# A change to a kernel

A Trainium2 kernel in raw Bass. Each change is traced through the code before it is run; then its result is given, and at the end why.

## The inputs

From the reference program:

~~~python
D_MODEL = 1024
BATCH = 1
SEQ = 256
DEPTH = 1
D_MIX = D_MODEL
GLA_HEADS = 4
GLA_HEAD_V = (D_MIX // 2) // GLA_HEADS
GLA_HEAD_K = GLA_HEAD_V // 2
GLA_GATE_RANK = 16
GLA_GATE_TAU = 16.0
GLA_CHUNK = 64
MOBA_HEADS = 4
MOBA_HEAD_DIM = (D_MIX - GLA_HEADS * GLA_HEAD_V) // MOBA_HEADS
MOBA_BLOCK = 256
MOBA_TOPK = 3
MOBA_QUERY_GROUP = 8
ROPE_THETA = 10000.0
D_FF = -(-8 * D_MODEL // (3 * 256)) * 256
EPS = 1e-6
GLA_QK = GLA_HEADS * GLA_HEAD_K
GLA_V = GLA_HEADS * GLA_HEAD_V
MOBA_W = MOBA_HEADS * MOBA_HEAD_DIM
IN_SIZES = (GLA_QK, GLA_QK, GLA_V, GLA_V, GLA_GATE_RANK, MOBA_W, MOBA_W, MOBA_W)
IN_OFFSETS = tuple(int(o) for o in np.cumsum((0,) + IN_SIZES))
D_IN_PROJ = IN_OFFSETS[-1]
kernel_name = "hymba_gla_moba_hybrid_block"
_drawn_inputs = setup_inputs
def setup_inputs(seed: int = 0) -> dict:
    key = jax.random.key(seed)
    ks = jax.random.split(key, 16)
    f32 = jnp.float32
    nrm = lambda k, shape, fan: jax.random.normal(k, shape, f32) * (fan ** -0.5)
    gain = lambda k, shape: 1.0 + 0.02 * jax.random.normal(k, shape, f32)
    x = jax.random.normal(ks[0], (BATCH, SEQ, D_MODEL), f32)
    offsets = jax.random.randint(ks[1], (BATCH, 1), 0, 1024, dtype=jnp.int32)
    positions = (offsets + jnp.arange(SEQ, dtype=jnp.int32)[None, :]).astype(jnp.int32)
    return {
        "x": x,
        "positions": positions,
        "norm1_gain": gain(ks[2], (DEPTH, D_MODEL)),
        "w_in": nrm(ks[3], (DEPTH, D_MODEL, D_IN_PROJ), D_MODEL),
        "w_gate_up": nrm(ks[4], (DEPTH, GLA_GATE_RANK, GLA_QK), GLA_GATE_RANK),
        "b_gate": 0.1 * jax.random.normal(ks[5], (DEPTH, GLA_QK), f32),
        "gla_out_gain": gain(ks[6], (DEPTH, GLA_HEAD_V)),
        "moba_out_gain": gain(ks[7], (DEPTH, MOBA_HEAD_DIM)),
        "w_out": nrm(ks[8], (DEPTH, D_MIX, D_MODEL), D_MIX),
        "norm2_gain": gain(ks[9], (DEPTH, D_MODEL)),
        "w_ffn_gate": nrm(ks[10], (DEPTH, D_MODEL, D_FF), D_MODEL),
        "w_ffn_up": nrm(ks[11], (DEPTH, D_MODEL, D_FF), D_MODEL),
        "w_ffn_down": nrm(ks[12], (DEPTH, D_FF, D_MODEL), D_FF),
        "final_norm_gain": gain(ks[13], (D_MODEL,)),
    }
def setup_inputs(seed=0):
    import zlib
    import numpy as np
    out = dict(_drawn_inputs(seed))
    spreads = {}
    factors = {'b_gate': 3.565,
     'gla_out_gain': 7.518,
     'moba_out_gain': 4.533,
     'norm2_gain': 4.757,
     'final_norm_gain': 2.75}
    for name, (base, spread) in spreads.items():
        noise = np.random.default_rng([zlib.crc32(name.encode()), seed]).standard_normal(out[name].shape)
        drawn = base * np.exp(spread * noise) if base else spread * noise
        out[name] = __import__('jax').numpy.asarray(drawn.astype(out[name].dtype))
    for name, factor in factors.items():
        out[name] = (out[name] * factor).astype(out[name].dtype)
    return out
~~~

## The kernel

This version passes the check below. Parts that the changes do not touch are left out, as marked.

~~~python
from contextlib import ExitStack
import numpy as np
import concourse.bass as bass
from concourse import mybir
P = 128
SEQ, D = 256, 1024
T = SEQ // P
KC = D // P
HEADS = 4
DV = 128
DK = 64
PAIRS = HEADS // 2
CHUNK = 64
CHUNKS = SEQ // CHUNK
RANK = 16
TAU = 16.0
QK = HEADS * DK
W = HEADS * DV
HALF = DV // 2
D_FF = 2816
EPS = 1e-6
ROPE_THETA = 10000.0
GQK, GV, GR, LOW, MQ, MK, MV = np.cumsum([0, 2 * QK, W, W, RANK, W, W]).tolist()
BLOCKS = (GQK, MQ, MK, MV, GV, GR)
FF = 256
PHASES = D_FF // FF
UNIT = 2048
RAW, RING = 3, 6
IN_UNITS, OUT_UNITS = 2 * len(BLOCKS), 4
PHASE0 = IN_UNITS + OUT_UNITS
UNITS = PHASE0 + 3 * PHASES
LOOPED = (PHASES - 3) // 2
LOW_COPIES = [P, KC, P // (2 * RANK), RANK]
SCALE = float(DV) ** -0.5
GATE_UP_BANKS = ((0, 3), (2, 3))
MASKED = -3.0e38
PI_BELOW = float(np.nextafter(np.float32(np.pi), np.float32(0)))
MAGIC = 1.5 * 2.0 ** 23
NORM1_ROW, NORM2_ROW, GLA_ROW, MOBA_ROW, GAIN_ROWS = 0, KC, 2 * KC, 2 * KC + 1, 2 * KC + 2
TWO_PI_BITS, TWO_PI_SCALE = 0x6487ED5110B4611A62633145C, 96
def two_pi_parts(n):
    rest, parts = TWO_PI_BITS, []
    for _ in range(n):
        grain = 1 << max(rest.bit_length() - 12, 0)
        part = rest // grain * grain
        parts.append(float(part) / 2.0 ** TWO_PI_SCALE)
        rest -= part
    return parts
def phase_unit(j):
    return PHASE0 + 3 * j - (1 if j else 0)
def fill(u):
    return u // RAW + (1 if u % RAW else 0)
def build_block(nc, x, positions, norm1_gain, w_in, w_gate_up, b_gate, gla_out_gain, moba_out_gain,
                w_out, norm2_gain, w_ffn_gate, w_ffn_up, w_ffn_down, final_norm_gain, inv_freq, out):
    f32, f32r, i32 = mybir.dt.float32, mybir.dt.float32r, mybir.dt.int32
    ALU = mybir.AluOpType
    ACT = mybir.ActivationFunctionType
    AX = mybir.AxisListType
    with ExitStack() as ctx:
        def sb(name, shape, dt=f32):
            return ctx.enter_context(nc.sbuf_tensor(name, [P, *shape], dt))
        def sem(name):
            return ctx.enter_context(nc.semaphore(name))
        acc = ctx.enter_context(nc.psum_tensor("acc", [P, 4, 512], f32))
        aux = ctx.enter_context(nc.psum_tensor("aux", [P, 4, 512], f32))
# ... lines 66 to 68 left out
        x_sb = sb("x_sb", [T, D])
        aT_hi = sb("aT_hi", [KC, SEQ], f32r)
        aT_lo = sb("aT_lo", [KC, SEQ], f32r)
# ... lines 72 to 94 left out
        rstd = sb("rstd", [3, T])
# ... lines 96 to 120 left out
        gain_f = reuse_a[:, :]
# ... lines 122 to 131 left out
        out_sb = reuse_e[:, :].rearrange("p (t n) -> p t n", t=T)
# ... lines 133 to 140 left out
        silu_r = reuse_f[:, 0:1024].rearrange("p (t h v) -> p t h v", t=T, h=HEADS)
# ... lines 142 to 173 left out
        unit_used = sem("unit_used")
# ... lines 175 to 180 left out
        tile0_in_psum = sem("tile0_in_psum")
# ... lines 182 to 212 left out
        silu_r_ready = sem("silu_r_ready")
        heads_ready = sem("heads_ready")
        headsT_in_psum = sem("headsT_in_psum")
        headsT_hi_ready = sem("headsT_hi_ready")
        headsT_lo_ready = sem("headsT_lo_ready")
        mixed_in_psum = sem("mixed_in_psum")
        x2_ready = sem("x2_ready")
        x2T_in_psum = sem("x2T_in_psum")
# ... lines 221 to 229 left out
        x3_ready = sem("x3_ready")
# ... lines 231 to 234 left out
        def _(sp):
            for t in range(T):
                sp.dma_start(x_sb[:, t, :], x[0, t * P:(t + 1) * P, :]).then_inc(x_loaded[t], 16)
            def load_unit(slot, parts):
                for dst, src in parts:
                    sp.dma_start(dst, src).then_inc(raw_loaded[slot], 16)
            def rows_unit(slot, w, row, n_rows, col, width):
                buf = raw[:, slot, :].rearrange("p (k n) -> p k n", k=n_rows)
                half = n_rows // 2
                load_unit(slot, [(buf[:, h * half:(h + 1) * half, :],
                                  w[row + h * half * P:row + (h + 1) * half * P, col:col + width]
                                  .rearrange("(k p) n -> p k n", p=P)) for h in range(2)])
            def gate_up_unit(slot, j, h):
                buf = raw[:, slot, :].rearrange("p (k w n) -> p k w n", k=4, w=2)
                rows = slice(4 * P * h, 4 * P * (h + 1))
                load_unit(slot, [(buf[:, :, g, :], w[0, rows, bass.ds(j * FF, FF)].rearrange("(k p) n -> p k n", p=P))
                                 for g, w in enumerate((w_ffn_gate, w_ffn_up))])
            def down_unit(slot, j):
                buf = raw[:, slot, :].rearrange("p (k n) -> p k n", k=2)
                load_unit(slot, [(buf[:, k, :], w_ffn_down[0, bass.ds(j * FF + k * P, P), :]) for k in range(2)])
            def raw_free(u):
                if isinstance(u, int) and u == RAW:
                    sp.wait_ge(first_lo_ready, 4)
                else:
                    sp.wait_ge(lo_ready, u - RAW)
# ... lines 260 to 266 left out
            for row, n_rows, src in ((NORM2_ROW, KC, norm2_gain.rearrange("l (k p) -> (l k) p", p=P)),
                                     (GLA_ROW, 1, gla_out_gain), (MOBA_ROW, 1, moba_out_gain)):
                sp.dma_start(other_rows[row - KC:row - KC + n_rows, :], src).then_inc(rows_loaded, 16)
            for n in range(2):
                sp.dma_start(w_up[n * RANK:(n + 1) * RANK, :], w_gate_up[0]).then_inc(up_loaded, 16)
# ... lines 272 to 279 left out
            def ffn_units(j, u, slot, with_down=True):
                for h in range(2):
                    raw_free(u + h)
                    gate_up_unit((slot + h) % RAW, j, h)
                if with_down:
                    raw_free(u + 2)
                    down_unit((slot + 2) % RAW, j - 1)
# ... lines 287 to 303 left out
        def _(pool):
            n_seq = [0]
            def then(ins):
                n_seq[0] += 1
                ins.then_inc(pool_seq, 1)
                pool.wait_ge(pool_seq, n_seq[0])
# ... lines 310 to 338 left out
            def wide_rstd(norm, t):
                pool.wait_ge(ss_ready, norm * T + t + 1)
                then(nc.gpsimd.tensor_scalar(ms[:, norm, t:t + 1], ss[:, norm, t:t + 1], 1.0 / D, EPS, ALU.mult, ALU.add))
                nc.gpsimd.tensor_tensor(rstd[:, norm, t:t + 1], ms[:, norm, t:t + 1], minus_half[:, 0:1],
                                        ALU.pow).then_inc(rstd_ready, 1)
# ... lines 344 to 350 left out
            for group in range(2):
                pool.wait_ge(ms_h_ready, group + 1)
                nc.gpsimd.tensor_tensor(rstd_h[:, group, :], ms_h[:, group, :], minus_half[:, :],
                                        ALU.pow).then_inc(rstd_h_ready, 1)
# ... lines 355 to 363 left out
        def _(pe):
            def product(dst, k, t, right_hi, right_lo, first, last, left_hi=aT_hi, left_lo=aT_lo):
                tok = slice(t * P, (t + 1) * P)
                nc.tensor.matmul(dst, left_hi[:, k, tok], right_hi, start=first, stop=False)
                nc.tensor.matmul(dst, left_hi[:, k, tok], right_lo, start=False, stop=False)
                return nc.tensor.matmul(dst, left_lo[:, k, tok], right_hi, start=False, stop=last)
            def unit_ready(u):
                pe.wait_ge(hi_ready, u)
                pe.wait_ge(lo_ready, u)
            def weights(slot, width, k, lo=0, hi=None):
                hi = width if hi is None else hi
                return (w_hi[:, slot, k * width + lo:k * width + hi], w_lo[:, slot, k * width + lo:k * width + hi])
            pe.wait_ge(ident_built, 1)
            pe.wait_ge(norm1_loaded, 16)
            nc.tensor.transpose(acc[:, 3, NORM1_ROW:NORM1_ROW + KC], gain_rows[0:KC, :],
                                ident[0:KC, 0:KC]).then_inc(gains_in_psum, 1)
            def warm_up(n):
                for _ in range(n):
                    nc.tensor.transpose(acc[:, 2, 0:P], ident[:, :], ident[:, :])
# ... lines 383 to 392 left out
            def first_unit():
                for k in range(4):
                    pe.wait_ge(xT_hi_ready, k + 1)
                    pe.wait_ge(xT_lo_ready, k + 1)
                    pe.wait_ge(first_hi_ready, k + 1)
                    pe.wait_ge(first_lo_ready, k + 1)
                    for t in range(T):
                        last = product(acc[:, t, :], k, t, *weights(0, 512, k), k == 0, False)
                last.then_inc(unit_used, 1)
            def other_gains():
                pe.wait_ge(gains_ready, 1)
                pe.wait_ge(rows_loaded, 48)
                nc.tensor.transpose(acc[:, 3, 0:GAIN_ROWS - KC], other_rows[0:GAIN_ROWS - KC, :],
                                    ident[0:GAIN_ROWS - KC, 0:GAIN_ROWS - KC]).then_inc(gains_in_psum, 1)
            def gate_low():
                pe.wait_ge(low_hi_ready, 1)
                pe.wait_ge(low_lo_ready, 1)
                pe.wait_ge(xT_hi_ready, KC)
                pe.wait_ge(xT_lo_ready, KC)
                for k in range(KC):
                    left = w_hi[:, RING - 1, k * P:(k + 1) * P]
                    nc.tensor.matmul(acc[:, 2, 0:SEQ], left, aT_hi[:, k, :], start=k == 0, stop=False)
                    last = nc.tensor.matmul(acc[:, 2, 0:SEQ], left, aT_lo[:, k, :], start=False, stop=k == KC - 1)
                last.then_inc(low_in_psum, 1)
            def in_unit(u, midway=()):
                b, h = u // 2, u % 2
                unit_ready(u)
# ... lines 420 to 424 left out
                for t in range(T):
# ... lines 426 to 428 left out
                    if h == 1 and t == 0:
                        last.then_inc(tile0_in_psum, 1)
                    if t == 0:
                        for step in midway:
                            step()
                last.then_inc(unit_used, 1)
            def transposes(bank, blocks):
                for n, src in enumerate(blocks):
                    last = nc.tensor.transpose(aux[:, bank, n * P:(n + 1) * P], src, ident[:, :])
                return last
            def logits():
                pe.wait_ge(lowT_ready, 1)
                pe.wait_ge(up_loaded, 32)
                for t in range(T):
                    last = nc.tensor.matmul(aux[:, 1, t * QK:(t + 1) * QK], lowT[0:2 * RANK, t * P:(t + 1) * P],
                                            w_up[0:2 * RANK, :], start=True, stop=True)
                last.then_inc(logits_in_psum, 1)
            def cumulate():
                pe.wait_ge(log_a_ready, 1)
                pe.wait_ge(consts_built, 1)
                for t in range(T):
                    nc.tensor.matmul(aux[:, 2, t * QK:(t + 1) * QK], tri_cum[:, :], log_a[:, t, :], start=True, stop=True)
                    nc.tensor.matmul(aux[:, 3, t * QK:(t + 1) * QK], tri_rest[:, :], log_a[:, t, :], start=True, stop=True)
                    for pair in range(PAIRS):
                        c = pair * CHUNKS + 2 * t
                        last = nc.tensor.matmul(aux[:, 0, c:c + 2], log_a[:, t, pair * P:(pair + 1) * P],
                                                chunk_ind[:, :], start=True, stop=True)
                last.then_inc(cum_in_psum, 1)
            def gla_transposed():
                pe.wait_ge(gla_ops_ready, 2)
                for bank, src in ((1, q_dec), (2, k_inv)):
                    transposes(bank, [src[:, t, pair * P:(pair + 1) * P] for pair in range(PAIRS)
                                      for t in range(T)]).then_inc(glaT_in_psum, 1)
            def moba_transposed(which):
                pe.wait_ge(rotated, which + 1)
                if which == 1:
                    pe.wait_ge(mT_by_act, 1)
                    pe.wait_ge(mT_by_dve, 1)
                for n, bank in enumerate((3, 0)):
                    transposes(bank, [m_rot[:, which, t, h, :] for h in (2 * n, 2 * n + 1)
                                      for t in range(T)]).then_inc(mT_in_psum, 1)
            def gla_scores():
                pe.wait_ge(glaT_by_act, 2)
                pe.wait_ge(glaT_by_dve, 1)
                for t, bank in ((0, 1), (1, 2)):
                    tok = slice(t * P, (t + 1) * P)
                    for pair in range(PAIRS):
                        last = nc.tensor.matmul(aux[:, bank, pair * SEQ:(pair + 1) * SEQ], kiT[:, pair, tok],
                                                qdT[:, pair, :, tok], start=True, stop=True)
                    last.then_inc(a_in_psum, 1)
            def moba_scores():
                pe.wait_ge(mT_by_act, 2)
                pe.wait_ge(mT_by_dve, 2)
# ... lines 482 to 486 left out
                for h in range(HEADS):
                    last = nc.tensor.matmul(aux[:, 2 + h // 2, (h % 2) * SEQ:(h % 2 + 1) * SEQ], mT[:, 0, h, P:SEQ],
                                            mT[:, 1, h, :], start=True, stop=True)
                    if h % 2:
                        last.then_inc(scores_in_psum, 1)
            def probs_transposed():
                pe.wait_ge(probs_ready, 2)
                for bank, (s, k) in enumerate(((s_0, 0), (s_1, 0), (s_1, P))):
                    transposes(bank, [s[:, h, k:k + P] for h in range(HEADS)]).then_inc(probT_in_psum, 1)
            def moba_outputs():
                pe.wait_ge(probT_by_act, 2)
                pe.wait_ge(probT_by_dve, 1)
                pe.wait_ge(block_ready, 8)
                for t, bank in ((0, 3), (1, 0)):
                    for h in range(HEADS):
                        for k in range(t + 1):
                            last = nc.tensor.matmul(aux[:, bank, h * DV:(h + 1) * DV], probT[:, t + k, h, :],
                                                    mv[:, k, h * DV:(h + 1) * DV], start=k == 0, stop=k == t)
                    last.then_inc(moba_in_psum, 1)
            def gla_updates():
                pe.wait_ge(block_ready, 10)
                pe.wait_ge(gla_ops_ready, 3)
                for c in range(CHUNKS - 1):
                    t, rows = c // 2, slice((c % 2) * CHUNK, (c % 2 + 1) * CHUNK)
                    for h in range(HEADS):
                        pair, half = h // 2, slice((h % 2) * DK, (h % 2 + 1) * DK)
                        col = (c // 2) * PAIRS * DV + pair * DV
                        last = nc.tensor.matmul(aux[half, 1 + c % 2, col:col + DV],
                                                k_end[rows, t, h * DK:(h + 1) * DK], gv[rows, t, h * DV:(h + 1) * DV],
                                                start=True, stop=True)
                last.then_inc(update_in_psum, 1)
            def gla_outputs():
                pe.wait_ge(a_ready, 2)
                pe.wait_ge(states_ready, 1)
                for t in range(T):
# ... lines 522 to 529 left out
                                                    state[:, c - 1, pair, :], start=False, stop=True,
                                                    skip_group_check=True)
                    last.then_inc(gla_in_psum, 1)
            def heads_transposed(group, banks):
                for t, bank in enumerate(banks):
                    n = 2 * group + t
                    pe.wait_ge(heads_ready, n + 1)
                    o = (o_moba, o_gla)[group]
                    transposes(bank, [o[:, t, h, :] for h in range(HEADS)]).then_inc(headsT_in_psum, 1)
            def out_product(t, group, n):
                for k in range(4):
                    u = IN_UNITS + 2 * group + k // 2
                    last = product(acc[:, 2 * t + n, :], (KC // 2, 0)[group] + k, t,
                                   *weights(u % RING, D, k % 2, 512 * n, 512 * n + 512),
                                   group == 0 and k == 0, group == 1 and k == 3)
                    if t == 1 and n == 1 and k % 2:
                        last.then_inc(unit_used, 1)
                if group == 1 and not (t == 1 and n == 1):
                    last.then_inc(mixed_in_psum, 1)
            def x2_transposed(t, banks):
                for n, bank in enumerate(banks):
                    pe.wait_ge(x2_ready, 2 * t + n + 1)
                    transposes(bank, [x_sb[:, t, k * P:(k + 1) * P] for k in range(4 * n, 4 * n + 4)]).then_inc(x2T_in_psum, 1)
            def gate_up(slot, h, t, parity):
                for k in range(4):
                    last = product(aux[:, GATE_UP_BANKS[parity][t], :], 4 * h + k, t, *weights(slot, 512, k),
                                   h == 0 and k == 0, h == 1 and k == 3)
                if t == 1:
                    last.then_inc(unit_used, 1)
                elif h == 1:
                    last.then_inc(gu_in_psum, 1)
            def hidden_transposed(j):
                pe.wait_ge(hidden_ready, j * 2)
                if not isinstance(j, int) or j > 1:
                    pe.wait_ge(hiddenT_hi_ready, j - 1)
                    pe.wait_ge(hiddenT_lo_ready, j - 1)
                transposes(1, [hidden[:, t, k * P:(k + 1) * P] for k in range(2)
                               for t in range(T)]).then_inc(hiddenT_in_psum, 1)
            def down(slot, j, tiles=range(T), first=False, last=False):
                pe.wait_ge(hiddenT_hi_ready, j)
                pe.wait_ge(hiddenT_lo_ready, j)
                hi, lo = (aT_hi, aT_lo) if last else (pT_hi, pT_lo)
                for t in tiles:
                    for n in range(2):
                        for k in range(2):
                            ins = product(acc[:, 2 * t + n, :], k, t, *weights(slot, D, k, 512 * n, 512 * n + 512),
                                          first and k == 0, last and k == 1, hi, lo)
                        if last:
                            ins.then_inc(down_in_psum, 1)
                if not last and tiles[-1] == T - 1:
                    ins.then_inc(unit_used, 1)
            def gate_up_phase(j, u, slot, parity):
                unit_ready(u)
                gate_up(slot % RING, 0, 0, parity)
                hidden_transposed(j)
                gate_up(slot % RING, 0, 1, parity)
                unit_ready(u + 1)
                for t in range(T):
                    gate_up((slot + 1) % RING, 1, t, parity)
            def ffn_phase(j, u, slot, parity, first=False):
                gate_up_phase(j, u, slot, parity)
                unit_ready(u + 2)
                down((slot + 2) % RING, j, first=first)
            midway = {3: [cumulate], 6: [gla_scores], 7: [lambda: moba_transposed(1)], 9: [probs_transposed],
                      10: [gla_updates], 11: [gla_outputs]}
            after = {0: [gate_low, other_gains], 1: [logits], 4: [gla_transposed],
                     5: [lambda: moba_transposed(0)], 7: [moba_scores], 9: [moba_outputs],
                     11: [lambda: heads_transposed(0, (3, 0))]}
            for u in range(IN_UNITS):
                if u == 0:
                    first_unit()
                else:
                    in_unit(u, midway.get(u, ()))
                for step in after.get(u, ()):
                    step()
            for t in range(T):
                pe.wait_ge(headsT_hi_ready, t + 1)
                pe.wait_ge(headsT_lo_ready, t + 1)
                pe.wait_ge(block_ready, 10) if t == 0 else pe.wait_ge(silu_r_ready, 2)
                for n in range(2):
                    if t == 0 and n == 0:
                        unit_ready(IN_UNITS + 1)
                    out_product(t, 0, n)
            heads_transposed(1, (1, 2))
            unit_ready(IN_UNITS + 3)
            for t in range(T):
                pe.wait_ge(headsT_hi_ready, 2 + t + 1)
                pe.wait_ge(headsT_lo_ready, 2 + t + 1)
                for n in range(2):
                    out_product(t, 1, n)
                    if t == 1 and n == 0:
                        x2_transposed(0, (0, 3))
            for t in range(T):
                pe.wait_ge(x2T_hi_ready, (t + 1) * KC)
                pe.wait_ge(x2T_lo_ready, (t + 1) * KC)
                for h in range(2):
                    unit_ready(PHASE0 + h)
                    gate_up((PHASE0 + h) % RING, h, t, 0)
                    if t == 0 and h == 0:
                        x2_transposed(1, (1, 2))
            ffn_phase(1, phase_unit(1), phase_unit(1), 1, first=True)
            with pe.Fori(0, LOOPED) as i:
                for a in range(2):
                    ffn_phase(i * 2 + (2 + a), i * 6 + phase_unit(2 + a), phase_unit(2 + a), a)
            j, u = PHASES - 1, phase_unit(PHASES - 1)
            gate_up_phase(j, u, u, j % 2)
            unit_ready(u + 2)
            down((u + 2) % RING, j, tiles=(0,))
            hidden_transposed(PHASES)
            down((u + 2) % RING, j, tiles=(1,))
            unit_ready(UNITS - 1)
            down((UNITS - 1) % RING, PHASES, last=True)
        @block.scalar
        def _(act):
            n_seq = [0]
            def then(ins):
                n_seq[0] += 1
                ins.then_inc(act_seq, 1)
                act.wait_ge(act_seq, n_seq[0])
            act.dma_start(gain_rows[0:KC, :], norm1_gain.rearrange("l (k p) -> (l k) p", p=P)).then_inc(norm1_loaded, 16)
            nc.scalar.preload_act_table(ACT.Exp)
            def split_as(slot, fill, used=None):
                act.wait_ge(raw_loaded[slot % RAW], fill * 32)
                if used is not None:
                    act.wait_ge(unit_used, used)
                nc.scalar.copy(w_hi[:, slot % RING, :], raw[:, slot % RAW, :]).then_inc(hi_ready, 1)
            def split(u):
                split_as(u, fill(u), u - RING + 1 if u >= RING else None)
            def sum_squares(norm, t):
                nc.scalar.activation((reuse_c[:, 0:D], reuse_f[:, 0:D])[t] if norm == 0 else reuse_f[:, t * D:(t + 1) * D],
                                     x_sb[:, t, :], ACT.Square, accum_out=ss[:, norm, t:t + 1]).then_inc(ss_ready, 1)
            def take_block(b, dst):
                for t in range(T):
                    if t == 0:
                        act.wait_ge(tile0_in_psum, b + 1)
                    else:
                        act.wait_ge(unit_used, 2 * b + 2)
                    act.wait_ge(rstd_ready, t + 1)
                    nc.scalar.activation(dst[:, t], acc[:, 2 * (b % 2) + t, :], ACT.Copy,
                                         scale=rstd[:, 0, t:t + 1]).then_inc(block_ready, 1)
            def take_xT(chunks):
                for k in chunks:
                    act.wait_ge(xT_in_psum, k // 2 + 1)
                    nc.scalar.mul(aT_hi[:, k, :], aux[:, k // 2, (k % 2) * SEQ:(k % 2 + 1) * SEQ],
                                  gains[:, NORM1_ROW + k:NORM1_ROW + k + 1]).then_inc(xT_hi_ready, 1)
            def split_first(half):
                act.wait_ge(first_loaded[half], 16)
                for k in (2 * half, 2 * half + 1):
                    nc.scalar.copy(w_hi[:, 0, k * 512:(k + 1) * 512], raw[:, 0, k * 512:(k + 1) * 512]).then_inc(first_hi_ready, 1)
# ... lines 679 to 711 left out
            nc.scalar.activation(cos_t[:, :, :], sin_arg.rearrange("p (t d) -> p t d", t=T), ACT.Sin,
                                 bias=half_pi[:, :], scale=-1.0).then_inc(sin_ready, 1)
            nc.scalar.preload_act_table(ACT.Exp)
            split(7)
# ... lines 716 to 740 left out
            nc.scalar.preload_act_table(ACT.Silu)
            split(13)
            for b in range(2):
                act.wait_ge(probT_in_psum, b + 1)
                nc.scalar.copy(probT[:, b, :, :], aux[:, b, :].rearrange("p (h q) -> p h q", h=HEADS)).then_inc(probT_by_act, 1)
            split(14)
            take_block(4, gv)
            for t, bank in ((0, 3), (1, 0)):
                act.wait_ge(moba_in_psum, t + 1)
                nc.scalar.activation(squares[:, t * W:(t + 1) * W], aux[:, bank, :], ACT.Square).then_inc(sq_ready, 1)
            split(15)
            split(16)
            for t in range(T):
                if t == 0:
                    act.wait_ge(tile0_in_psum, len(BLOCKS))
                else:
                    act.wait_ge(unit_used, IN_UNITS)
                nc.scalar.activation(silu_r[:, t, :, :], acc[:, 2 + t, :].rearrange("p (h v) -> p h v", h=HEADS), ACT.Silu,
                                     scale=rstd[:, 0, t:t + 1]).then_inc(silu_r_ready, 1)
            def take_headsT(group, banks):
                row = (MOBA_ROW, GLA_ROW)[group]
                base = (HEADS, 0)[group]
                for t, bank in enumerate(banks):
                    act.wait_ge(headsT_in_psum, 2 * group + t + 1)
                    nc.scalar.mul(aT_hi[:, base:base + HEADS, t * P:(t + 1) * P],
                                  aux[:, bank, :].rearrange("p (h q) -> p h q", h=HEADS),
                                  gains[:, row:row + 1]).then_inc(headsT_hi_ready, 1)
            take_headsT(0, (3, 0))
            act.wait_ge(ms_h_ready, 1)
            for t in range(T):
                act.wait_ge(gla_in_psum, t + 1)
                nc.scalar.activation(squares[:, t * W:(t + 1) * W], aux[:, 1 + t, :], ACT.Square).then_inc(sq_ready, 1)
            split(17)
            take_headsT(1, (1, 2))
            def take_x2T(t, banks):
                for k in range(KC):
                    act.wait_ge(x2T_in_psum, 2 * t + k // 4 + 1)
                    nc.scalar.mul(aT_hi[:, k, t * P:(t + 1) * P], aux[:, banks[k // 4], (k % 4) * P:(k % 4 + 1) * P],
                                  gains[:, NORM2_ROW + k:NORM2_ROW + k + 1]).then_inc(x2T_hi_ready, 1)
            def take_gate(j, u, parity):
                for t in range(T):
                    if t == 0:
                        act.wait_ge(gu_in_psum, j + 1)
                    else:
                        act.wait_ge(unit_used, u + 2)
                    if isinstance(j, int):
                        act.wait_ge(rstd_ready, T + t + 1)
                    nc.scalar.activation(silu_g[:, t, :], aux[:, GATE_UP_BANKS[parity][t], 0:FF], ACT.Silu,
                                         scale=rstd[:, 1, t:t + 1]).then_inc(silu_ready, 1)
            split(18)
            split(19)
            take_x2T(0, (0, 3))
            sum_squares(1, 0)
            take_x2T(1, (1, 2))
            sum_squares(1, 1)
            split(20)
            take_gate(0, PHASE0, 0)
            def take_hiddenT(dst):
                nc.scalar.copy(dst, aux[:, 1, :].rearrange("p (k s) -> p k s", k=2)).then_inc(hiddenT_hi_ready, 1)
            def ffn_phase(j, u, fills, slot, parity, n_units=3):
                act.wait_ge(hiddenT_in_psum, j)
                act.wait_ge(unit_used, u)
                take_hiddenT(pT_hi[:, :, :])
                for n in range(n_units):
                    split_as(slot + 3 + n, fills - (0 if (slot + n) % RAW else 1), u + (n + 4 - RING))
                take_gate(j, u, parity)
# ... lines 807 to 815 left out
            for n in range(2 * T):
                t, cols = n // 2, slice((n % 2) * 512, (n % 2 + 1) * 512)
                act.wait_ge(x3_ready, n + 1)
                nc.scalar.activation(reuse_f[:, n * 512:(n + 1) * 512], x_sb[:, t, cols], ACT.Square,
                                     accum_out=ss_f[:, t, n % 2:n % 2 + 1]).then_inc(x3_sums_ready, 1)
        @block.vector
        def _(dve):
            n_seq = [0]
            def then(ins):
                n_seq[0] += 1
                ins.then_inc(dve_seq, 1)
                dve.wait_ge(dve_seq, n_seq[0])
            def split(u, slot=None):
                slot = u if slot is None else slot
                dve.wait_ge(hi_ready, u)
                nc.vector.tensor_tensor(w_lo[:, slot % RING, :], raw[:, slot % RAW, :],
                                        w_hi[:, slot % RING, :].bitcast(f32), ALU.subtract).then_inc(lo_ready, 1)
            def lo_of_scaled(out_lo, src, gain, hi):
                return nc.vector.scalar_tensor_tensor(out=out_lo, in0=src, scalar=gain, in1=hi.bitcast(f32),
                                                      op0=ALU.mult, op1=ALU.subtract)
            def take_xT(chunks):
                for k in chunks:
                    dve.wait_ge(xT_hi_ready, k // 2 * 2 + 2)
                    lo_of_scaled(aT_lo[:, k, :], aux[:, k // 2, (k % 2) * SEQ:(k % 2 + 1) * SEQ],
                                 gains[:, NORM1_ROW + k:NORM1_ROW + k + 1], aT_hi[:, k, :]).then_inc(xT_lo_ready, 1)
            def split_first(k):
                dve.wait_ge(first_hi_ready, k + 1)
                cols = slice(k * 512, (k + 1) * 512)
                nc.vector.tensor_tensor(w_lo[:, 0, cols], raw[:, 0, cols], w_hi[:, 0, cols].bitcast(f32),
                                        ALU.subtract).then_inc(first_lo_ready, 1)
            dve.wait_ge(gains_in_psum, 1)
            nc.vector.tensor_copy(gains[:, 0:KC], acc[:, 3, 0:KC]).then_inc(gains_ready, 1)
            dve.wait_ge(gains_ready, 1)
            for k in range(4):
# ... lines 850 to 853 left out
            dve.wait_ge(low_in_psum, 1)
            nc.vector.tensor_copy(lowT[0:2 * RANK, :], acc[0:2 * RANK, 2, 0:SEQ]).then_inc(lowT_ready, 1)
            dve.wait_ge(gains_in_psum, 2)
            nc.vector.tensor_copy(gains[:, KC:GAIN_ROWS], acc[:, 3, 0:GAIN_ROWS - KC]).then_inc(gains_ready, 1)
            split(2)
            split(3)
# ... lines 860 to 871 left out
            def nearest_turns():
                then(nc.vector.tensor_scalar(turns, ang, 1.0 / (2.0 * np.pi), MAGIC, ALU.mult, ALU.add))
                then(nc.vector.tensor_scalar(turns, turns, -MAGIC, None, ALU.add))
            def take_off(n, part):
                then(nc.vector.scalar_tensor_tensor(out=ang, in0=n, scalar=-part, in1=ang, op0=ALU.mult, op1=ALU.add))
            nearest_turns()
# ... lines 878 to 888 left out
            then(nc.vector.tensor_scalar(ang, ang, PI_BELOW, -PI_BELOW, ALU.min, ALU.max))
            nc.vector.scalar_tensor_tensor(out=sin_arg, in0=ang, scalar=-1.0, in1=ang, op0=ALU.mult, op1=ALU.max).then_inc(angles_ready, 1)
            split(4)
            split(5)
            def rotate(which):
                dve.wait_ge(block_ready, 4 + 2 * which)
                dve.wait_ge(sin_ready, 1)
                cos, sin = (v[:, :, :].unsqueeze(2).to_broadcast([P, T, HEADS, HALF]) for v in (cos_t, sin_t))
                a, b = m_raw[:, :, :, 0:HALF], m_raw[:, :, :, HALF:DV]
                out_a, out_b = m_rot[:, which, :, :, 0:HALF], m_rot[:, which, :, :, HALF:DV]
                nc.vector.tensor_tensor(out_a, a, cos, ALU.mult)
                nc.vector.tensor_tensor(out_b, b, cos, ALU.mult)
                then(nc.vector.tensor_tensor(rot_tmp, b, sin, ALU.mult))
                then(nc.vector.tensor_tensor(out_a, out_a, rot_tmp, ALU.subtract))
                then(nc.vector.tensor_tensor(rot_tmp, a, sin, ALU.mult))
                nc.vector.tensor_tensor(out_b, out_b, rot_tmp, ALU.add).then_inc(rotated, 1)
            dve.wait_ge(cum_exp_ready, 1)
            dve.wait_ge(block_ready, 2)
            nc.vector.scalar_tensor_tensor(out=q_dec, in0=gqk[:, :, 0:QK], scalar=float(DK) ** -0.5, in1=q_dec,
                                           op0=ALU.mult, op1=ALU.mult).then_inc(gla_ops_ready, 1)
            nc.vector.tensor_tensor(k_inv, gqk[:, :, QK:2 * QK], k_inv, ALU.mult).then_inc(gla_ops_ready, 1)
            nc.vector.tensor_tensor(k_end, gqk[:, :, QK:2 * QK], k_end, ALU.mult).then_inc(gla_ops_ready, 1)
            split(6)
            split(7)
# ... lines 913 to 934 left out
            then(nc.vector.reduce_max(row_max[:, 0:HEADS], s_0, AX.X))
            nc.vector.tensor_scalar(neg_max[:, 0:HEADS], row_max[:, 0:HEADS], -SCALE, None, ALU.mult).then_inc(max_ready, 1)
            for n in range(2):
                dve.wait_ge(scores_in_psum, n + 2)
# ... lines 939 to 942 left out
            nc.vector.tensor_scalar(neg_max[:, HEADS:2 * HEADS], row_max[:, HEADS:2 * HEADS], -SCALE, None,
                                    ALU.mult).then_inc(max_ready, 1)
            split(12)
            split(13)
            dve.wait_ge(probT_in_psum, 3)
            nc.vector.tensor_copy(probT[:, 2, :, :], aux[:, 2, :].rearrange("p (h q) -> p h q", h=HEADS)).then_inc(probT_by_dve, 1)
            split(14)
            def head_squares(group):
                dve.wait_ge(sq_ready, 2 * group + 2)
                then(nc.vector.reduce_sum(ss_h[:, group, :], squares.rearrange("p (c v) -> p c v", v=DV), AX.X))
            def normed(group, t, bank, dst):
                factor = rstd_h[:, group, t * HEADS:(t + 1) * HEADS].unsqueeze(2).to_broadcast([P, HEADS, DV])
                return nc.vector.tensor_tensor(dst, aux[:, bank, :].rearrange("p (h v) -> p h v", h=HEADS), factor, ALU.mult)
# ... lines 956 to 959 left out
            nc.vector.scalar_tensor_tensor(out=ms_h[:, 0, :], in0=ss_h[:, 0, :], scalar=1.0 / DV, in1=l2_h[:, :],
                                           op0=ALU.mult, op1=ALU.add).then_inc(ms_h_ready, 1)
            dve.wait_ge(update_in_psum, 1)
            def update(c):
                col = (c // 2) * PAIRS * DV
                return aux[:, 1 + c % 2, col:col + PAIRS * DV].rearrange("p (a v) -> p a v", a=PAIRS)
# ... lines 966 to 969 left out
                                                          scalar=decay[:, pair, c:c + 1], in1=update(c)[:, pair, :],
                                                          op0=ALU.mult, op1=ALU.add)
                if c < CHUNKS - 2:
                    then(last)
            last.then_inc(states_ready, 1)
            dve.wait_ge(rstd_h_ready, 1)
            for t, bank in ((0, 3), (1, 0)):
                normed(0, t, bank, o_moba[:, t, :, :]).then_inc(heads_ready, 1)
            split(15)
            split(16)
            def take_headsT(group, banks):
                row = (MOBA_ROW, GLA_ROW)[group]
                base = (HEADS, 0)[group]
                for t, bank in enumerate(banks):
                    dve.wait_ge(headsT_hi_ready, 2 * group + t + 1)
                    dst = slice(base, base + HEADS), slice(t * P, (t + 1) * P)
                    lo_of_scaled(aT_lo[:, dst[0], dst[1]], aux[:, bank, :].rearrange("p (h q) -> p h q", h=HEADS),
                                 gains[:, row:row + 1], aT_hi[:, dst[0], dst[1]]).then_inc(headsT_lo_ready, 1)
            take_headsT(0, (3, 0))
            head_squares(1)
            nc.vector.tensor_scalar(ms_h[:, 1, :], ss_h[:, 1, :], 1.0 / DV, EPS, ALU.mult, ALU.add).then_inc(ms_h_ready, 1)
            dve.wait_ge(rstd_h_ready, 2)
            dve.wait_ge(silu_r_ready, 2)
            normed(1, 0, 1, o_gla[:, 0, :, :])
            then(normed(1, 1, 2, o_gla[:, 1, :, :]))
            for t in range(T):
                nc.vector.tensor_tensor(o_gla[:, t, :, :], o_gla[:, t, :, :], silu_r[:, t, :, :], ALU.mult).then_inc(heads_ready, 1)
            split(17)
            take_headsT(1, (1, 2))
            def residual(t, n, ready):
                cols = slice(512 * n, 512 * n + 512)
                nc.vector.tensor_tensor(x_sb[:, t, cols], acc[:, 2 * t + n, :], x_sb[:, t, cols], ALU.add).then_inc(ready, 1)
            def take_x2T(t, banks):
                for k in range(KC):
                    dve.wait_ge(x2T_hi_ready, t * KC + k // 4 * 4 + 4)
                    tok = slice(t * P, (t + 1) * P)
                    lo_of_scaled(aT_lo[:, k, tok], aux[:, banks[k // 4], (k % 4) * P:(k % 4 + 1) * P],
                                 gains[:, NORM2_ROW + k:NORM2_ROW + k + 1], aT_hi[:, k, tok]).then_inc(x2T_lo_ready, 1)
            for n in range(2):
                dve.wait_ge(mixed_in_psum, n + 1)
                residual(0, n, x2_ready)
            split(18)
            split(19)
            dve.wait_ge(mixed_in_psum, 3)
            residual(1, 0, x2_ready)
            take_x2T(0, (0, 3))
            dve.wait_ge(unit_used, PHASE0)
            residual(1, 1, x2_ready)
            take_x2T(1, (1, 2))
            split(20)
            def take_up(j, parity):
                for t in range(T):
                    dve.wait_ge(silu_ready, j * 2 + (t + 1))
                    nc.vector.scalar_tensor_tensor(out=hidden[:, t, :], in0=aux[:, GATE_UP_BANKS[parity][t], FF:2 * FF],
                                                   scalar=rstd[:, 1, t:t + 1], in1=silu_g[:, t, :],
                                                   op0=ALU.mult, op1=ALU.mult).then_inc(hidden_ready, 1)
            def take_hiddenT(j, hi, lo):
                dve.wait_ge(hiddenT_hi_ready, j)
                nc.vector.tensor_tensor(lo, aux[:, 1, :].rearrange("p (k s) -> p k s", k=2), hi.bitcast(f32),
                                        ALU.subtract).then_inc(hiddenT_lo_ready, 1)
            def ffn_phase(j, u, slot, parity, n_units=3):
                take_hiddenT(j, pT_hi[:, :, :], pT_lo[:, :, :])
                for n in range(n_units):
                    split(u + 3 + n, slot + 3 + n)
                take_up(j, parity)
            take_up(0, 0)
            ffn_phase(1, phase_unit(1), phase_unit(1), 1)
            with dve.Fori(0, LOOPED) as i:
                for a in range(2):
                    ffn_phase(i * 2 + (2 + a), i * 6 + phase_unit(2 + a), phase_unit(2 + a), a)
            ffn_phase(PHASES - 1, phase_unit(PHASES - 1), phase_unit(PHASES - 1), (PHASES - 1) % 2, n_units=1)
            take_hiddenT(PHASES, aT_hi[:, 0:2, :], aT_lo[:, 0:2, :])
            dve.wait_ge(gain_f_loaded, 16)
            for n in range(2 * T):
                dve.wait_ge(down_in_psum, n + 1)
                residual(n // 2, n % 2, x3_ready)
            for t in range(T):
                for half in range(2):
                    cols = slice(half * 512, (half + 1) * 512)
                    dve.wait_ge(x3_ready, 2 * t + half + 1)
                    last = nc.vector.tensor_tensor(out_sb[:, t, cols], x_sb[:, t, cols], gain_f[:, cols], ALU.mult)
            then(last)
            for t in range(T):
                dve.wait_ge(rstd_ready, 2 * T + t + 1)
                for half in range(2):
                    cols = slice(half * 512, (half + 1) * 512)
                    nc.vector.tensor_scalar(out_sb[:, t, cols], out_sb[:, t, cols], rstd[:, 2, t:t + 1], None,
                                            ALU.mult).then_inc(out_ready, 1)
_INS = ["x", "positions", "norm1_gain", "w_in", "w_gate_up", "b_gate", "gla_out_gain", "moba_out_gain", "w_out",
        "norm2_gain", "w_ffn_gate", "w_ffn_up", "w_ffn_down", "final_norm_gain"]
def kernel(**inputs):
    import numpy as _np
    import concourse.bacc as _bacc
# ... lines 1063 to 1067 left out
    args = [nc.dram_tensor(f"in_{name}", a.shape, _mybir.dt.from_np(a.dtype), kind="ExternalInput").ap()
            for name, a in arrays.items()]
    out = nc.dram_tensor("out", (1, SEQ, D), _mybir.dt.float32, kind="ExternalOutput").ap()
# ... lines 1071 to 1074 left out
~~~

## The check

Each version is built for the chip and then run in the instruction-level simulator with its race detector on. The run must end, and the outputs must be finite and agree with the reference within bounds. A version can fail by a data race, a semaphore race, a deadlock, NaN or inf, wrong values, a read of memory that it has not written, or a refusal by the build. The simulator fills memory that was never written with NaN and refuses most reads of bytes that still belong to an earlier tile.

## Change 1, to the kernel above

~~~diff
--- before.py
+++ after.py
@@ -33,6 +33,7 @@
 LOW_COPIES = [P, KC, P // (2 * RANK), RANK]
 SCALE = float(DV) ** -0.5
 GATE_UP_BANKS = ((0, 3), (2, 3))
+X2T_BANKS = (0, 3, 1, 2)
 MASKED = -3.0e38
 PI_BELOW = float(np.nextafter(np.float32(np.pi), np.float32(0)))
 MAGIC = 1.5 * 2.0 ** 23
@@ -546,14 +547,17 @@
                         last.then_inc(unit_used, 1)
                 if group == 1 and not (t == 1 and n == 1):
                     last.then_inc(mixed_in_psum, 1)
-            def x2_transposed(t, banks):
-                for n, bank in enumerate(banks):
-                    pe.wait_ge(x2_ready, 2 * t + n + 1)
-                    transposes(bank, [x_sb[:, t, k * P:(k + 1) * P] for k in range(4 * n, 4 * n + 4)]).then_inc(x2T_in_psum, 1)
-            def gate_up(slot, h, t, parity):
+            def x2_transposed(part):
+                t, n = part // 2, part % 2
+                pe.wait_ge(x2_ready, part + 1)
+                transposes(X2T_BANKS[part], [x_sb[:, t, k * P:(k + 1) * P]
+                                             for k in range(4 * n, 4 * n + 4)]).then_inc(x2T_in_psum, 1)
+            def gate_up(slot, h, t, parity, midway=None):
                 for k in range(4):
                     last = product(aux[:, GATE_UP_BANKS[parity][t], :], 4 * h + k, t, *weights(slot, 512, k),
                                    h == 0 and k == 0, h == 1 and k == 3)
+                    if k == 1 and midway is not None:
+                        midway()
                 if t == 1:
                     last.then_inc(unit_used, 1)
                 elif h == 1:
@@ -590,11 +594,10 @@
                 gate_up_phase(j, u, slot, parity)
                 unit_ready(u + 2)
                 down((slot + 2) % RING, j, first=first)
-            midway = {3: [cumulate], 6: [gla_scores], 7: [lambda: moba_transposed(1)], 9: [probs_transposed],
-                      10: [gla_updates], 11: [gla_outputs]}
-            after = {0: [gate_low, other_gains], 1: [logits], 4: [gla_transposed],
-                     5: [lambda: moba_transposed(0)], 7: [moba_scores], 9: [moba_outputs],
-                     11: [lambda: heads_transposed(0, (3, 0))]}
+            midway = {3: [cumulate], 6: [lambda: moba_transposed(0)], 7: [lambda: moba_transposed(1)],
+                      9: [probs_transposed], 10: [gla_updates], 11: [lambda: heads_transposed(0, (3, 0)), gla_outputs]}
+            after = {0: [gate_low, other_gains], 1: [logits], 4: [gla_transposed], 6: [gla_scores],
+                     7: [moba_scores], 9: [moba_outputs]}
             for u in range(IN_UNITS):
                 if u == 0:
                     first_unit()
@@ -609,24 +612,23 @@
                 for n in range(2):
                     if t == 0 and n == 0:
                         unit_ready(IN_UNITS + 1)
+                    if t == 1 and n == 1:
+                        heads_transposed(1, (1, 2))
                     out_product(t, 0, n)
-            heads_transposed(1, (1, 2))
             unit_ready(IN_UNITS + 3)
             for t in range(T):
                 pe.wait_ge(headsT_hi_ready, 2 + t + 1)
                 pe.wait_ge(headsT_lo_ready, 2 + t + 1)
                 for n in range(2):
                     out_product(t, 1, n)
-                    if t == 1 and n == 0:
-                        x2_transposed(0, (0, 3))
+                    if 2 * t + n > 0:
+                        x2_transposed(2 * t + n - 1)
             for t in range(T):
                 pe.wait_ge(x2T_hi_ready, (t + 1) * KC)
                 pe.wait_ge(x2T_lo_ready, (t + 1) * KC)
                 for h in range(2):
                     unit_ready(PHASE0 + h)
-                    gate_up((PHASE0 + h) % RING, h, t, 0)
-                    if t == 0 and h == 0:
-                        x2_transposed(1, (1, 2))
+                    gate_up((PHASE0 + h) % RING, h, t, 0, (lambda: x2_transposed(3)) if t == 0 and h == 0 else None)
             ffn_phase(1, phase_unit(1), phase_unit(1), 1, first=True)
             with pe.Fori(0, LOOPED) as i:
                 for a in range(2):
@@ -750,13 +752,6 @@
                 nc.scalar.activation(squares[:, t * W:(t + 1) * W], aux[:, bank, :], ACT.Square).then_inc(sq_ready, 1)
             split(15)
             split(16)
-            for t in range(T):
-                if t == 0:
-                    act.wait_ge(tile0_in_psum, len(BLOCKS))
-                else:
-                    act.wait_ge(unit_used, IN_UNITS)
-                nc.scalar.activation(silu_r[:, t, :, :], acc[:, 2 + t, :].rearrange("p (h v) -> p h v", h=HEADS), ACT.Silu,
-                                     scale=rstd[:, 0, t:t + 1]).then_inc(silu_r_ready, 1)
             def take_headsT(group, banks):
                 row = (MOBA_ROW, GLA_ROW)[group]
                 base = (HEADS, 0)[group]
@@ -765,17 +760,24 @@
                     nc.scalar.mul(aT_hi[:, base:base + HEADS, t * P:(t + 1) * P],
                                   aux[:, bank, :].rearrange("p (h q) -> p h q", h=HEADS),
                                   gains[:, row:row + 1]).then_inc(headsT_hi_ready, 1)
+            def take_r(t):
+                nc.scalar.activation(silu_r[:, t, :, :], acc[:, 2 + t, :].rearrange("p (h v) -> p h v", h=HEADS), ACT.Silu,
+                                     scale=rstd[:, 0, t:t + 1]).then_inc(silu_r_ready, 1)
+            act.wait_ge(tile0_in_psum, len(BLOCKS))
+            take_r(0)
             take_headsT(0, (3, 0))
             act.wait_ge(ms_h_ready, 1)
             for t in range(T):
                 act.wait_ge(gla_in_psum, t + 1)
                 nc.scalar.activation(squares[:, t * W:(t + 1) * W], aux[:, 1 + t, :], ACT.Square).then_inc(sq_ready, 1)
+            act.wait_ge(unit_used, IN_UNITS)
+            take_r(1)
             split(17)
             take_headsT(1, (1, 2))
-            def take_x2T(t, banks):
+            def take_x2T(t):
                 for k in range(KC):
                     act.wait_ge(x2T_in_psum, 2 * t + k // 4 + 1)
-                    nc.scalar.mul(aT_hi[:, k, t * P:(t + 1) * P], aux[:, banks[k // 4], (k % 4) * P:(k % 4 + 1) * P],
+                    nc.scalar.mul(aT_hi[:, k, t * P:(t + 1) * P], aux[:, X2T_BANKS[2 * t + k // 4], (k % 4) * P:(k % 4 + 1) * P],
                                   gains[:, NORM2_ROW + k:NORM2_ROW + k + 1]).then_inc(x2T_hi_ready, 1)
             def take_gate(j, u, parity):
                 for t in range(T):
@@ -789,9 +791,9 @@
                                          scale=rstd[:, 1, t:t + 1]).then_inc(silu_ready, 1)
             split(18)
             split(19)
-            take_x2T(0, (0, 3))
+            take_x2T(0)
             sum_squares(1, 0)
-            take_x2T(1, (1, 2))
+            take_x2T(1)
             sum_squares(1, 1)
             split(20)
             take_gate(0, PHASE0, 0)
@@ -999,23 +1001,23 @@
             def residual(t, n, ready):
                 cols = slice(512 * n, 512 * n + 512)
                 nc.vector.tensor_tensor(x_sb[:, t, cols], acc[:, 2 * t + n, :], x_sb[:, t, cols], ALU.add).then_inc(ready, 1)
-            def take_x2T(t, banks):
+            def take_x2T(t):
                 for k in range(KC):
                     dve.wait_ge(x2T_hi_ready, t * KC + k // 4 * 4 + 4)
                     tok = slice(t * P, (t + 1) * P)
-                    lo_of_scaled(aT_lo[:, k, tok], aux[:, banks[k // 4], (k % 4) * P:(k % 4 + 1) * P],
+                    lo_of_scaled(aT_lo[:, k, tok], aux[:, X2T_BANKS[2 * t + k // 4], (k % 4) * P:(k % 4 + 1) * P],
                                  gains[:, NORM2_ROW + k:NORM2_ROW + k + 1], aT_hi[:, k, tok]).then_inc(x2T_lo_ready, 1)
             for n in range(2):
                 dve.wait_ge(mixed_in_psum, n + 1)
                 residual(0, n, x2_ready)
             split(18)
-            split(19)
             dve.wait_ge(mixed_in_psum, 3)
             residual(1, 0, x2_ready)
-            take_x2T(0, (0, 3))
+            take_x2T(0)
             dve.wait_ge(unit_used, PHASE0)
             residual(1, 1, x2_ready)
-            take_x2T(1, (1, 2))
+            take_x2T(1)
+            split(19)
             split(20)
             def take_up(j, parity):
                 for t in range(T):
~~~

### Trace

1. The hunks in order.
 - `X2T_BANKS = (0, 3, 1, 2)`: a new constant for four `aux` banks.
 - `x2_transposed(part)` waits on `x2_ready`, reads `x_sb`, writes `aux` and increments `x2T_in_psum`. `gate_up` gains a `midway` hook after k == 1.
 - The schedule tables move `moba_transposed(0)` into unit 6, `gla_scores` after unit 6, and `heads_transposed(0, (3, 0))` into unit 11, ahead of `gla_outputs`.
 - `heads_transposed(1, (1, 2))` goes before the last group-0 product. x2 parts 0, 1 and 2 follow group-1 products, and part 3 goes inside the first `gate_up`.
 - ACT: `take_r(0)`, `take_headsT(0)`, the GLA squares, then the `unit_used` wait and `take_r(1)`. `take_x2T(t)` indexes the constant.
 - DVE: the same indexing, and `split(19)` moves behind `take_x2T(1)`.

2. x2 parts: are the bank and the count right for each? Parts 0..3 wait for `x2_ready` 1..4 and use banks 0, 3, 1, 2. ACT waits `2 * t + k // 4 + 1`, that is 1, 2, 3, 4, and reads the same indices. The old tuples (0, 3) and (1, 2) flatten to the same four numbers, so the mapping agrees.

3. May ACT overwrite `aT_hi` tile 0 after part 0? Part 0 is issued after `out_product(0, 1, 1)`, the last group-1 product on tile 0. The Trainium skill's TensorE page says matmuls start and complete in program order, so `x2T_in_psum` = 1 covers those reads. Part 2 follows `out_product(1, 1, 1)`, so tile 1 is covered as well.

4. Are banks free for parts 0..3? Banks 0 and 3 held group-0 headsT. Their readers are covered by `headsT_hi_ready` and `headsT_lo_ready` at 2, waited on before t = 1 of group 0. Banks 1 and 2 held group-1 headsT, covered by counts 4 before parts 2 and 3. The first `gate_up` writes bank 0 while part 3 writes bank 2, so the open accumulation is untouched. Its overwrite of bank 0 waits for `x2T_hi_ready` and `x2T_lo_ready` at 8, and tile 1's use of bank 3 waits for 16.

5. Can part 3 hang? It needs `x2_ready` 4, hence `residual(1, 1)`, hence `unit_used` 16. Group 0 gives 13 and 14, and group 1 gives 15 and 16, all issued earlier. Before that wait DVE needs `mixed_in_psum` 3 and `take_x2T(0)`, fed by parts 0 and 1. No cycle appears.

6. `split(19)` late on DVE: who needs `lo_ready` 19? The first `gate_up` needs 16 and then 17, and `split(18)` has already given 18. SP's `raw_free(22)` needs 19 and only delays a load. ACT's `split(20)` needs `unit_used` 15 and raw unit 20, whose load needs `lo_ready` 17. ACT writes slot 20 % 6 = 2, while DVE's unit 19 uses slot 1. These are distinct.

7. Unit 6: the PE order becomes tile 0, `moba_transposed(0)`, tile 1, `gla_scores`. Of the splits of units 6 and 7, ACT's `split(7)` and DVE's `split(6)`, `split(7)` are printed ahead of the left-out takes. `moba_transposed(0)` still precedes `gla_scores`, and `moba_transposed(1)` still follows. Part of `in_unit` is left out, so its accumulator waits are not judged. The printed waits on `rotated`, `glaT_by_act` and `glaT_by_dve` travel with the helpers.

8. Unit 11, `heads_transposed(0, (3, 0))` at midway: can it get its inputs? `heads_ready` 1 and 2 come from `normed(0, ...)`, after `update_in_psum`, which unit 10 gave. ACT supplied `sq_ready` 2 after `moba_in_psum`. DVE finished reading banks 3 and 0 when the corresponding `heads_ready` arrived. The operation can run, and its banks are free.

9. What does its signal release? Each transposed tile increments `headsT_in_psum`, reaching 1 and then 2 in the middle of unit 11. ACT has only `act.wait_ge(tile0_in_psum, len(BLOCKS))` and `take_r(0)` ahead of `take_headsT(0, (3, 0))`. `tile0_in_psum` = 6 is incremented at h == 1, t == 0, before the midway steps. So ACT may execute
 `nc.scalar.mul(aT_hi[:, base:base + HEADS, t * P:(t + 1) * P], ...)`
 with base = `(HEADS, 0)[0]` = 4. At t = 0 it writes chunks 4..7, columns 0..127; at t = 1, chunks 4..7, columns 128..255.

10. Who still reads those bytes? Unit 11 has b = 5, h = 1, and its second pass is t = 1. A block is two units of four 512-wide row chunks, since UNIT = 2048 = 4 * 512. `first_unit` covers k = 0..3, so the second half covers chunks 4..7. The product call in `in_unit` is left out; the unit size and D = 8 chunks give this range. `product` takes `left_hi[:, k, tok]` and `left_lo[:, k, tok]` from `aT_hi` and `aT_lo`, with `tok` = 128..255. These are the bytes ACT's t = 1 write replaces, and the PE reads them only after both midway steps.

11. Tile 0 is safe: its unit-11 products precede the transposes in PE order. Does anything hold ACT's tile-1 write until PE's tile 1 ends? The old ACT order had `act.wait_ge(unit_used, IN_UNITS)` before `take_headsT(0)`, and the old PE order put the transposes after unit 11. The new PE order puts them before tile 1, and the ACT wait now stands after `take_headsT(0)` and the GLA squares. `headsT_in_psum` 2 proves only the work ahead of it. No printed edge orders the write with the reads.

12. Could the PE be held the other way, reading after ACT on purpose? The reads need the transposed x scaled by `norm1_gain`, not the MoBA heads, and PE's waits on `headsT_hi_ready` come only after unit 11. The write can land before, during or after the reads. DVE has the same fault in `aT_lo`: `take_headsT(0)` there waits for `headsT_hi_ready` 2 and not for `unit_used` 12.

13. `heads_transposed(1, (1, 2))` early: it needs `heads_ready` 3 and 4, hence `silu_r_ready` 2 and `sq_ready` 4. ACT reaches both after `unit_used` 12, already given. Group 1 writes chunks 0..3, while the remaining group-0 product reads 4..7. This place closes.

14. Weighing. The x2 reordering, the late `split(19)` and the early group-1 transposes hold. The fault met first is in unit 11: ACT's write of `aT_hi[:, 4:8, 128:256]`, and DVE's of `aT_lo`, are unordered with PE's tile-1 reads. Wrong R-gate values would follow on many schedules, but the missing order itself exists on every schedule, so the race detector is expected to report a data race. The remaining doubt is the left-out product line.

Verdict before the run: it fails with a data race (chance of passing: 4 in 100).

### Result

The version failed with a data race.

~~~text
RaceCondition: Single-core race (core 0)
READ(aT_hi) without proper synchronization with prior op WRITE(aT_hi) which is Activation instruction #70, but this READ is only synchronized with Activation instructions through #65.
Prior Instruction I-1595 : ACT Activation wait:S[headsT_in_psum]>=2 out=[dt.float32r@aT_hi_set+1152:[[2048, 128], [256, 4], [1, 128]]] in=[dt.float32@aux_set:[[2048, 128], [1, 512]], 0, dt.float32@gains_set+17:[[18, 128], [1, 1]], 0] func=ActivationFunctionType.Identity  update:S[headsT_hi_ready]++1
Current Instruction I-809 :  PE Matmult out=[dt.float32@acc_set+1536:[[2048, 128], [1, 512]]] in=[dt.float32r@w_hi_set+10240:[[12288, 128], [1, 512]], dt.float32r@aT_hi_set+1152:[[2048, 128], [1, 128]]] start_tensor_calc=False stop_tensor_calc=False tile_size=(128, 128) tile_position=(0, 0) 
~~~

## Trying a fix

Step 11. The Activation write's `aT_hi_set+1152` is 4 * 256 + 128, chunk 4 of tile 1. The Matmult reads it for `acc_set+1536`, bank 3, with `w_hi_set+10240`, slot 5, unit 11. ACT's tile-1 write needs `unit_used` 12; DVE's then follows through `headsT_hi_ready` 2.

~~~diff
--- before.py
+++ after.py
@@ -758,4 +758,6 @@
                 for t, bank in enumerate(banks):
                     act.wait_ge(headsT_in_psum, 2 * group + t + 1)
+                    if group == 0 and t == 1:
+                        act.wait_ge(unit_used, IN_UNITS)
                     nc.scalar.mul(aT_hi[:, base:base + HEADS, t * P:(t + 1) * P],
                                   aux[:, bank, :].rearrange("p (h q) -> p h q", h=HEADS),
~~~

`unit_used` 12 comes after the last tile-1 product of unit 11, so it orders ACT's write directly and DVE's `aT_lo` write through `headsT_hi_ready` 2. Tile 0 needs only the transposes' signal. The new wait should not deadlock: before that count PE needs `states_ready` and `a_ready`, neither of which likely depends on ACT's later work. A second race in the moved unit-6 steps or in left-out lines is the remaining risk, judged small. Chance of passing: 88 in 100.

The patched version passed the check.

The pass confirms that the added wait removes the reported race and does not deadlock; the patched version was not run on a chip. The forecast's view of `a_ready` was a guess at left-out lines. The patch cures the fault and orders only the tile-1 write directly. It gives up the overlap of that write, and of the GLA squares behind it on ACT, with unit 11's tile 1. The later wait before `take_r(1)` is now redundant.

## Why change 1 failed

Before the change two things protected these bytes: the transposes followed all of unit 11 in PE order, and `act.wait_ge(unit_used, IN_UNITS)` stood before `take_headsT(0, (3, 0))`. The rule comes from the race message and the Trainium skill's overview: engines run independently and only semaphores order them. A chip could feed MoBA heads into the R product, so harm is real (not run).

The trace in hindsight. Steps 9 to 11 decided it. Step 10 inferred the chunk range across the left-out product line; the message's offsets confirm it.

Step 13 is false in "ACT reaches both after `unit_used` 12": in the failing version both GLA squares, which bring `sq_ready` to 4, stand before `act.wait_ge(unit_used, IN_UNITS)`, and only `silu_r_ready` 2 follows it. Its conclusion still holds, and in the patched version the squares do follow such a wait.

Step 12's second fault, DVE's write of `aT_lo`, was not reported. The patched version orders it through `headsT_hi_ready` 2. It keeps the x2 reordering and the late `split(19)`, and its pass bears out steps 2 to 6 on them, in the simulator only.

To carry over. When a producer step is moved into the middle of a unit, follow its semaphore to the consumer's write and compare that write's chunks and token columns with what the unit's remaining tiles still read. Check also whether the same change moved a completion wait behind that write.
